# A change to a kernel

A Trainium2 kernel in Tile. Each change is traced through the code before it is run; then its result is given, and at the end why.

## The inputs

From the reference program:

~~~python
D_MODEL = 1024
BATCH = 1
SEQ = 256
DEPTH = 2
GRID_W = 64
ROPE_THETA = 10000.0
EPS = 1e-6
Q_BLOCK = 128
MLA_HEADS = 8
MLA_Q_LORA = 256
MLA_KV_LORA = 128
MLA_NOPE = 64
MLA_ROPE = 32
MLA_V = 64
MLA_QK = MLA_NOPE + MLA_ROPE
GQA_HEADS = 8
GQA_KV_HEADS = 2
GQA_HEAD_DIM = 64
POOL_WINDOWS = (2, 4, 8, 16)
POOL_GROUPS = 4
POOL_GROUP = 128
POOL_WIDTH = POOL_GROUPS * POOL_GROUP
N_BRANCH = 3
MLA_OUT = MLA_HEADS * MLA_V
GQA_OUT = GQA_HEADS * GQA_HEAD_DIM
D_FF = 2816
CONV_W = 3
IN_SIZES = (MLA_Q_LORA, MLA_KV_LORA, MLA_ROPE,
            GQA_HEADS * GQA_HEAD_DIM, GQA_KV_HEADS * GQA_HEAD_DIM, GQA_KV_HEADS * GQA_HEAD_DIM,
            POOL_WIDTH, N_BRANCH * D_MODEL)
IN_WIDTH = (MLA_Q_LORA + MLA_KV_LORA + MLA_ROPE
            + (GQA_HEADS + 2 * GQA_KV_HEADS) * GQA_HEAD_DIM
            + POOL_WIDTH + N_BRANCH * D_MODEL)
PLE_DIM = 256
HEAD_DIM = 64
DIFF_HEADS = 4
DSA_HEADS = 8
IDX_HEADS = 8
IDX_DIM = 64
TOPK_MAX = 256
N_GROUPS = 4
D_EXPERT = 256
def setup_inputs(seed=0):
    out = dict(first_inputs(seed))
    for name, value in second_inputs(seed + 1).items():
        if name != "x":
            out[name + "_2"] = value
    return out
def setup_inputs(seed=0):
    import zlib
    import numpy as np
    out = dict(_drawn_inputs(seed))
    spreads = {}
    factors = {'mla_q_norm_g': 2.944,
     'mla_q_head_g': 2.921,
     'mla_k_head_g': 2.713,
     'gqa_q_head_g': 3.018,
     'gqa_k_head_g': 2.96,
     'ffn_conv_b': 2.801,
     'diff_subln_g_2': 8.0,
     'ln1_g_2': 2.866,
     'ln1_b_2': 2.937,
     'b_route_group_2': 8.0,
     'b_route_expert_2': 8.0,
     'ln2_g_2': 3.539,
     'ln2_b_2': 3.038}
    for name, (base, spread) in spreads.items():
        noise = np.random.default_rng([zlib.crc32(name.encode()), seed]).standard_normal(out[name].shape)
        drawn = base * np.exp(spread * noise) if base else spread * noise
        out[name] = __import__('jax').numpy.asarray(drawn.astype(out[name].dtype))
    for name, factor in factors.items():
        out[name] = (out[name] * factor).astype(out[name].dtype)
    return out
~~~

## The kernel

This version passes the check below. Parts that the changes do not touch are left out, as marked.

~~~python
import math
from contextlib import ExitStack, nullcontext
import numpy as np
import concourse.bass as bass
import concourse.tile as tile
from concourse import mybir
F32 = mybir.dt.float32
F32R = mybir.dt.float32r
I32 = mybir.dt.int32
AF = mybir.ActivationFunctionType
ALU = mybir.AluOpType
AX = mybir.AxisListType
PSUM = bass.MemoryType.PSUM
P = 128
S = 256
# ... lines 16 to 22 left out
CAP = 32
# ... lines 24 to 27 left out
T_AN, T_FN, T_PS, T_CW, T_CB, T_QN, T_KVN, T_SUB, T_LG, T_LB = 0, 8, 16, 20, 152, 196, 198, 199, 200, 208
# ... lines 29 to 43 left out
class Merge:
# ... lines 45 to 47 left out
    def gate(self, b, cb):
        def f():
            net = self.net
            g = self.g[b, cb] = net.big([P, 4, S], name="gate")
# ... lines 52 to 55 left out
    def add(self, b, cb):
        def f():
# ... lines 58 to 60 left out
            first, last = b == self.order[0], b == self.order[-1]
            if first:
                self.m[cb] = net.big([P, 4, S], name="m")
            if last and self.parts is None:
                self.parts = net.new_h()
            def done(j, ps):
                g = self.g[b, cb][:, 2 * j:2 * j + 2]
                m = self.m[cb][:, 2 * j:2 * j + 2]
                if first:
                    nc.vector.scalar_tensor_tensor(m, g, 1.0, ps, op0=ALU.add, op1=ALU.mult)
                    return
                u = net.t2([P, 2, S])
                nc.vector.scalar_tensor_tensor(u, g, 1.0, ps, op0=ALU.add, op1=ALU.mult)
                nc.gpsimd.tensor_add(m, m, u)
                if last:
# ... lines 76 to 80 left out
class Net:
    def __init__(self, ctx, tc, ins, out, ring=6, hl=4, nb4=13, dbg=None):
        self.tc, self.nc, self.i, self.out, self.dbg = tc, tc.nc, ins, out, dbg or {}
        pool = lambda name, bufs, **k: ctx.enter_context(tc.tile_pool(name=name, bufs=bufs, **k))
        self.cp = pool("cp", 1)
        self.ring = pool("ring", ring)
        self.hl = pool("hl", hl)
        self.b4 = pool("b4", nb4)
# ... lines 89 to 91 left out
        self.acc = pool("acc", 4, space=PSUM)
# ... lines 93 to 99 left out
    def nm(self, s):
        self.n += 1
        return f"{s}_{self.n}"
    def big(self, shape, dt=F32, name="b"):
        return self.b4.tile(shape, dt, tag="b4", name=self.nm(name))
    def tmp(self, tag, shape, dt=F32, bufs=None):
        return self.tp.tile(shape, dt, tag=tag, name=self.nm(tag), **({"bufs": bufs} if bufs else {}))
# ... lines 107 to 112 left out
    def pacc(self):
        return self.acc.tile([P, 512], F32, tag="acc", name=self.nm("acc"))
    def pw(self):
        return self.w.tile([P, 512], F32, tag="w", name=self.nm("w"))
    def load_raw(self, src, shape):
        t = self.ring.tile([P, 2048], F32, tag="ring", name=self.nm("ring"))
# ... lines 119 to 131 left out
        at = (l * cols + c0) * rows + k0 * P * n
# ... lines 133 to 140 left out
    def unit(self, src):
# ... lines 142 to 145 left out
        step = -(-a // -(-a * per // 1024))
        for k in range(0, a, step):
            m = min(step, a - k)
# ... lines 149 to 153 left out
    def mm3(self, out, a, b, start, stop):
        mm = self.nc.tensor.matmul
        mm(out, a[0], b[0], start=start, stop=False)
        mm(out, a[0], b[1], start=False, stop=False)
        mm(out, a[1], b[0], start=False, stop=stop)
# ... lines 159 to 162 left out
    def proj_tok(self, xs, w, nk, c0, n, done):
        acc = [self.pacc() for _ in range(2)]
        step = min(4, nk)
        for k0 in range(0, nk, step):
            u = self.unit((w, k0, step, c0, n))
            for t in range(2):
                for k in range(step):
                    self.mm3(acc[t][:, :n], xs(k0 + k, t), u[k], k0 + k == 0, k0 + k == nk - 1)
        self.flush()
        for t in range(2):
            done(t, acc[t])
    def proj_feat(self, x, w, nk, c0, done):
        n = 2048 // nk
        for c in range(0, 512, n):
            u = self.unit((w, 0, nk, c0 + c, n))
            for j in range(n // 256):
                ps = self.pacc()
# ... lines 180 to 182 left out
    def feat_pair(self, ps, x, u, c, cut=1):
        n = S // cut
        for t in range(cut):
            for f in range(2):
                for k in range(len(u)):
                    wt = [part[:, c + f * P:c + (f + 1) * P] for part in u[k]]
                    self.mm3(ps[:, f * S + t * n:f * S + (t + 1) * n], wt, [v[:, t * n:(t + 1) * n] for v in x(k)],
                             k == 0, k == len(u) - 1)
    def proj_full(self, xs, srcs, nu, done):
        acc = [[self.pacc() for _ in range(2)] for _ in range(2)]
        for i in range(nu - 2):
            self.full_step(acc, xs, srcs, [i], nu)
        self.full_step(acc, xs, srcs, [nu - 2, nu - 1], nu)
        for t in range(2):
            for c in range(2):
                done(t, c, acc[t][c])
    def full_step(self, acc, xs, srcs, steps, nu):
        us = [self.unit(srcs(i)) for i in steps]
        for t in range(2):
            for i, u in zip(steps, us):
                for c in range(2):
                    for k in range(2):
                        wt = [part[:, c * 512:(c + 1) * 512] for part in u[k]]
                        self.mm3(acc[t][c], xs(2 * i + k, t), wt, i == 0 and k == 0, i == nu - 1 and k == 1)
    def to_parts(self, hh, ll, ps, scale=None):
        nc = self.nc
        if scale is None:
# ... lines 210 to 222 left out
    def transpose_x(self, src, gcol=None):
        nc = self.nc
        hh, ll = self.new_h()
        for t in range(2):
            sl = slice(t * P, (t + 1) * P)
            for j in range(2):
                ps = self.pw().rearrange("p (a b) -> p a b", a=4)
# ... lines 230 to 232 left out
                if gcol is None:
# ... lines 234 to 238 left out
    def rms_transpose(self, gcol):
        nc = self.nc
        xn = []
        for t in range(2):
# ... lines 243 to 247 left out
            with self.tc.issue_after(self.last_pow) if t else nullcontext():
                nc.gpsimd.tensor_scalar(rs, ss[:, 0:1], ss[:, 1:2], D * EPS, op0=ALU.add, op1=ALU.add)
            self.last_pow = nc.gpsimd.tensor_tensor(rs, rs, self.half[:, :1], op=ALU.pow).ins
            v = self.big([P, D], name="xn")
# ... lines 252 to 278 left out
    def softmax_T(self, lq, rk, scale, mask=None):
        nc = self.nc
        ps = self.pw()
        nk = [P, S] if mask is not None else [S, S]
# ... lines 283 to 289 left out
        if mask is None:
# ... lines 291 to 293 left out
        else:
            src = self.t2([P, 512])
            for t in range(2):
                sl = slice(off[t], off[t] + nk[t])
                nc.vector.tensor_tensor_reduce(src[:, sl], ps[:, sl], mask[:, sl], 1.0, -3e38, ALU.add, ALU.max,
                                               mx[:, t:t + 1])
            nc.vector.tensor_scalar(nm, mx, -scale, None, op0=ALU.mult)
        for t in range(2):
            sl = slice(off[t], off[t] + nk[t])
            sc = scale if mask is not None else scale[:, t:t + 1]
# ... lines 304 to 312 left out
    def probs_T(self, pr, causal):
        nc = self.nc
        ps = self.pw()
# ... lines 316 to 328 left out
    def rsqrt(self, dst, src, eps):
        nc = self.nc
        nc.gpsimd.tensor_scalar(dst, src, eps, None, op0=ALU.add)
# ... lines 332 to 338 left out
    def pair_out(self, pts, vs, causal, hh, ll):
        nc = self.nc
        ps = self.pw()
# ... lines 342 to 350 left out
    def weave(*gens):
        seqs = [list(g) for g in gens]
        order = sorted(((i + 0.5) / len(s), n, i) for n, s in enumerate(seqs) for i in range(len(s)))
        for _, n, i in order:
            seqs[n][i]()
    def first_layer(self, l):
# ... lines 357 to 371 left out
        with self.tc.issue_after(self.last_pow):
# ... lines 373 to 380 left out
        def rope(dst, src, tab, t, nh, half, bt, add):
# ... lines 382 to 386 left out
            add(dst, dst, bt)
# ... lines 388 to 390 left out
        pq, pkv = self.pw(), self.pw()
# ... lines 392 to 410 left out
        cH = self.big([P, 3, S], F32R, "cH")
        cL = self.big([P, 3, S], F32R, "cL")
# ... lines 413 to 418 left out
        gqT = self.big([P, 4, S], name="gqT")
# ... lines 420 to 426 left out
        def gqa_q(t, ps):
# ... lines 428 to 438 left out
            def f():
                tr = self.pw()
# ... lines 441 to 444 left out
        def gqa_kv(t, ps):
# ... lines 446 to 455 left out
            def f():
                tr = self.pw()
# ... lines 458 to 464 left out
        qT = [self.big([96, 4, S], name="qT") for _ in range(2)]
        kT = [self.big([96, 4, S], name="kT") for _ in range(2)]
        vm = self.big([P, 2, 8, 64], name="vm")
        def head_T(dst, src, t):
            def f():
                tr = self.pw()
# ... lines 471 to 484 left out
        def kv_half(t, hf, ps):
# ... lines 486 to 490 left out
            nc.vector.tensor_scalar(s4, s4, ss[:, t, 2:3], 96 * EPS, op0=ALU.add, op1=ALU.add)
# ... lines 492 to 497 left out
        def up(w, nk, k0, n, fn):
            u = self.unit((w, 0, nk, 0, 2 * n))
            acc = {}
            for t in range(2):
                for hf in range(2):
                    ps = acc[t, hf] = self.pacc()
# ... lines 504 to 507 left out
            for (t, hf), ps in acc.items():
# ... lines 509 to 511 left out
        pa = self.big([P, 4, 272], name="pa")
# ... lines 513 to 518 left out
        def pool_branch():
            po.extend(self.big([P, 4, S], F32R, "po") for _ in range(2))
            pb = self.big([P, 4, 272], name="pb")
            pc = self.big([P, 3, 272], name="pc")
            add = nc.gpsimd.tensor_add
            add(pb[:, :, 1:272], pa[:, :, 0:271], pa[:, :, 1:272])
            add(pc[:, :, 2:271], pb[:, 1:, 1:270], pb[:, 1:, 3:272])
            add(pb[:, 2:, 4:269], pc[:, 1:, 2:267], pc[:, 1:, 6:271])
            add(pc[:, 2:, 8:265], pb[:, 3:, 4:261], pb[:, 3:, 12:269])
# ... lines 528 to 534 left out
            for j in range(2):
                ps = self.pw()
# ... lines 537 to 565 left out
        def alloc(parts, name):
            return lambda: parts.extend(self.big([P, 4, S], F32R, name) for _ in range(2))
# ... lines 568 to 573 left out
        self.weave([alloc(og, "og")] + [gqa_head(h) for h in range(8)],
                   [mg.gate(2, 1), pool_branch, mg.gate(1, 0), mg.add(2, 0), mg.add(2, 1)])
        self.weave([alloc(om, "om")] + [mla_head(h) for h in range(8)],
                   [mg.gate(1, 1), mg.add(1, 0), mg.add(1, 1), mg.gate(0, 0), mg.gate(0, 1)])
        mg.add(0, 0)()
        mg.add(0, 1)()
# ... lines 580 to 584 left out
    def residual(self, mh, ml, w, alpha):
        nc = self.nc
        def done(t, cb, ps):
            xv = self.x[:, t, cb * 512:(cb + 1) * 512]
            if alpha is None:
                nc.vector.tensor_add(xv, xv, ps)
            else:
                nc.vector.scalar_tensor_tensor(xv, xv, alpha, ps, op0=ALU.mult, op1=ALU.add)
        self.proj_full(lambda k, t: (mh[:, k, t * P:(t + 1) * P], ml[:, k, t * P:(t + 1) * P]),
                       lambda u: (w, 2 * u, 2, 0, D), 4, done)
    def ffn(self, l):
# ... lines 596 to 601 left out
        acc = [[self.pacc() for _ in range(2)] for _ in range(2)]
        parts = {}
        def up(j):
            ps = []
            for g in range(2):
                u = self.unit((w_up, 0, 8, g * DFF + j * 256, 256))
                ps.append(self.pw())
                self.feat_pair(ps[g], lambda k: (hh[:, k], ll[:, k]), u, 0)
            cv = [self.t2([P, 2, S]) for _ in range(2)]
            for g in range(2):
# ... lines 612 to 616 left out
                for f in range(2):
                    o, u = cv[g][:, f], ps[g][:, f * S:(f + 1) * S]
                    nc.vector.scalar_tensor_tensor(o[:, 1:], u[:, :S - 1], tap(0, f), o[:, 1:], op0=ALU.mult, op1=ALU.add)
                    nc.vector.scalar_tensor_tensor(o[:, :S - 1], u[:, 1:], tap(2, f), o[:, :S - 1], op0=ALU.mult,
                                                   op1=ALU.add)
            nc.scalar.activation(cv[0], cv[0], AF.Silu)
            nc.gpsimd.tensor_mul(cv[0], cv[0], cv[1])
            a = self.big([P, 2, 2, S], F32R, "a")
            nc.scalar.copy(a[:, 0], cv[0])
            self.mark = nc.vector.tensor_sub(a[:, 1], cv[0], a[:, 0].bitcast(F32)).ins
            parts[j] = a
        def down(*js):
# ... lines 629 to 631 left out
            self.full_step(acc, xs, lambda j: (w_dn, 2 * j, 2, 0, D), js, nb)
        for j in range(nb):
            up(j)
            if 0 < j < nb - 1:
                down(j - 1)
        down(nb - 2, nb - 1)
        for t in range(2):
            for cb in range(2):
                xv = self.x[:, t, cb * 512:(cb + 1) * 512]
                nc.vector.tensor_add(xv, xv, acc[t][cb])
# ... lines 642 to 648 left out
    def rotations(self):
# ... lines 650 to 653 left out
        with self.tc.issue_after(self.mark):
# ... lines 655 to 659 left out
        nc.vector.tensor_scalar(k, a, 1 / (2 * math.pi), magic, op0=ALU.mult, op1=ALU.add)
        nc.vector.tensor_scalar(k, k, -magic, None, op0=ALU.add)
        c1 = 6.28125
        c2 = float(np.float32(2 * math.pi - c1).view(np.int32) & ~0xFFF)
        c2 = float(np.array(int(c2), np.int32).view(np.float32))
        c3 = 2 * math.pi - c1 - c2
        for cc in (c1, c2, c3):
            nc.vector.scalar_tensor_tensor(a, k, -cc, a, op0=ALU.mult, op1=ALU.add)
# ... lines 668 to 670 left out
        nc.vector.tensor_scalar(b, b, -1.0, math.pi / 2, op0=ALU.mult, op1=ALU.add)
# ... lines 672 to 677 left out
        with self.tc.issue_after(self.last_pow):
# ... lines 679 to 681 left out
    def second_layer(self, l, out=None):
# ... lines 683 to 700 left out
        nc.gpsimd.tensor_scalar(nlam, nlam, -lam_init, None, op0=ALU.add)
# ... lines 702 to 709 left out
        iq = [self.big([P, 10, 64], name="iq") for _ in range(2)]
        iw = self.tmp("iw", [P, 2, 8], bufs=1)
        iqT = self.big([P, 4, S], name="iqT")
# ... lines 713 to 715 left out
        def idx_b(t, ps):
# ... lines 717 to 719 left out
            def f():
                tr, tk = self.pw(), self.pw()
# ... lines 722 to 731 left out
        def idx_scores(t):
            def f():
                n = P * (t + 1)
                sc = score[:, sls[t]]
                for j in range(4):
                    b, hs = 64 * (j % 2), (2 * (j // 2), 2 * (j // 2) + 1)
                    ps = self.pw()[:, :2 * n]
# ... lines 739 to 743 left out
                    for m, h in enumerate(hs):
                        nc.vector.scalar_tensor_tensor(sc, r[:, m * n:(m + 1) * n],
                                                       iw[:, t, 2 * h + j % 2:2 * h + j % 2 + 1],
                                                       cm[:, sls[t]] if j + m == 0 else sc, op0=ALU.mult, op1=ALU.add)
# ... lines 748 to 760 left out
        def heads_T(name, c0):
            dst = self.big([P, 4, S], name=name)
            def done(t, ps):
# ... lines 764 to 766 left out
                def f():
                    tr = self.pw()
# ... lines 769 to 774 left out
        def values(name, c0):
            dst = self.big([P, 2, 512], name=name)
# ... lines 777 to 787 left out
        def alloc(parts, name):
            return lambda: parts.extend(self.big([P, 4, S], F32R, name) for _ in range(2))
        def diff_head(h):
            def f():
# ... lines 792 to 800 left out
                for t in range(2):
                    nc.vector.scalar_tensor_tensor(pr[0][:, sls[t]], pr[1][:, sls[t]], r[:, t:t + 1], pr[0][:, sls[t]],
                                                   op0=ALU.mult, op1=ALU.add)
                pt = self.probs_T(pr[0], True)
                ps = self.pw()
                vv = lambda k: T["dv"][:, k, h * P:(h + 1) * P]
                nc.tensor.matmul(ps[:, :P], pt[:, :P], vv(0), start=True, stop=True)
                nc.tensor.matmul(ps[:, P:S], pt[:, P:S], vv(0), start=True, stop=False)
                nc.tensor.matmul(ps[:, P:S], pt[:, S:S + P], vv(1), start=False, stop=True)
                ss = self.tmp("dss", [P, 2], bufs=2)
                rs = self.tmp("drs", [P, 2], bufs=2)
                o = self.t2([P, S])
                for t in range(2):
                    nc.scalar.activation(o[:, t * P:(t + 1) * P], ps[:, t * P:(t + 1) * P], AF.Square,
                                         accum_out=ss[:, t:t + 1])
                nc.vector.scalar_tensor_tensor(rs, su[0], 128 * LN_EPS, su[0], op0=ALU.mult, op1=ALU.mult)
                nc.vector.tensor_add(ss, ss, rs)
                nc.gpsimd.tensor_tensor(rs, ss, self.half[:, :2], op=ALU.pow)
                for t in range(2):
                    nc.vector.tensor_scalar(o[:, t * P:(t + 1) * P], ps[:, t * P:(t + 1) * P], rs[:, t:t + 1], None,
                                            op0=ALU.mult)
                tr = self.pw()
                for t in range(2):
                    nc.tensor.transpose(tr[:, t * P:(t + 1) * P], o[:, t * P:(t + 1) * P], self.ident)
                self.to_parts(ya[0][:, h], ya[1][:, h], tr[:, :S], self.gsub[:, l])
            return f
        def dsa_head(h):
            def f():
                b, j = 64 * (h % 2), h // 2
                pr, su = self.softmax_T(lambda t: T["sq"][b:b + 64, j, t * P:(t + 1) * P],
                                        lambda n: T["sk"][b:b + 64, j, :n], 0.125, mb)
                self.normalise(pr, su, True)
                self.pts[h % 2] = self.probs_T(pr, True)
                if h % 2:
                    self.pair_out(self.pts, [lambda k, n=n: T["sv"][:, k, 64 * n:64 * n + 64] for n in (h - 1, h)],
                                  True, yb[0][:, j], yb[1][:, j])
            return f
        mg = Merge(self, xf, w_in, 3656, [(("w_branch_diff_2", l), ya), (("w_branch_dsa_2", l), yb)], (0, 1))
        self.weave([alloc(ya, "ya")] + [diff_head(h) for h in range(4)] + [topk(1)],
                   [late(heads_T, "sq", 1536), late(heads_T, "sk", 2048), late(values, "sv", 2560), mg.gate(0, 0)])
        self.weave([alloc(yb, "yb")] + [dsa_head(h) for h in range(8)],
                   [mg.gate(0, 1), mg.add(0, 0), mg.add(0, 1), mg.gate(1, 0), mg.gate(1, 1)])
        mg.add(1, 0)()
        mg.add(1, 1)()
        w_out = ("w_out_2", l)
        self.load_ahead([(w_out, k, 2, 0, D) for k in range(0, 8, 2)])
        self.early, self.slot = [], 0
        self.early = [self.weights(src) for src in [self.gate_embed(l)[:, 2 * n * D:2 * (n + 1) * D] for n in range(2)]
                      + [self.expert("gate", l, 0)]]
        self.residual(*mg.parts, w_out, ALPHA)
        self.dump("sr", l, self.x)
        nxt = [(("w_in_2", l + 1), k0, 4, c0, n) for c0, n in ((3072, 320), (3392, 264), (0, 512)) for k0 in (0, 4)][:5]
        self.experts(l, rows, lambda: self.load_ahead(nxt) if l + 1 < DEPTH else None)
        self.layer_norm(l, out)
    def norm_rows(self):
        r = self.ln_rows = self.cp.tile([8 * DEPTH, 512], F32, name="ln_rows")
# ... lines 857 to 864 stand in the diff
        return ps
    def moments(self, t):
        nc = self.nc
        st = self.tmp("st", [P, 2, 6], bufs=2)
        mv = self.tmp("mv", [P, 2], bufs=2)
        rs = self.tmp("lrs", [P, 1], bufs=2)
        for n in range(2):
            nc.vector.bn_stats(st[:, n], self.x[:, t, n * 512:(n + 1) * 512])
        nc.vector.bn_aggr(mv, st.rearrange("p a b -> p (a b)"))
        self.rsqrt(rs, mv[:, 1:2], LN_EPS)
# ... lines 875 to 881 stand in the diff
                sl = slice(h * 512, (h + 1) * 512)
                x = self.x[:, t, sl]
                nc.vector.scalar_tensor_tensor(x, x, mu, gb[h], op0=ALU.subtract, op1=ALU.mult)
                nc.vector.scalar_tensor_tensor(x, x, rs, gb[2 + h], op0=ALU.mult, op1=ALU.add)
                if out is not None:
                    nc.sync.dma_start(out[0, t * P:(t + 1) * P, sl], x)
    def experts(self, l, rows, ahead):
        nc, i = self.nc, self.i
        c = self.c
        v3 = lambda ap, a: ap.rearrange("p (a b) -> p a b", a=a)
        ft = self.ft[:, l]
        gain = lambda k: (ft[:, T_LG + k:T_LG + k + 1], ft[:, T_LB + k:T_LB + k + 1])
        wr = self.t2([P, 8, 64])
        nc.sync.dma_start(wr, i["wr"][l].rearrange("(p c) f -> p c f", p=P))
        z = [self.big([P, 8, P], name="z") for _ in range(2)]
        xr = [self.big([P, 4, S], name="xr") for _ in range(2)]
        lg, pick, m8, wk = (self.small([P, 2, 64])[:, :, :40] for _ in range(4))
        nc.gpsimd.memset(lg[:, :, 32:40], NEG)
        nc.gpsimd.memset(pick, 3e38)
        le = lg[:, :, :32].rearrange("p t (g e) -> p t g e", g=4)
        row = lambda a, t, g: a[:, t, 8 * g:8 * g + 8]
        e8, el, sel, w2 = (self.tmp(n, [P, 2, 8], bufs=1) for n in ("re8", "rel", "rsel", "rw2"))
        oh = self.tmp("roh", [P, 2, 4], bufs=1)
        sm, den = (self.tmp(n, [P, 2], bufs=1) for n in ("rsm", "rden"))
        pr4 = self.small([P, 2, 4, 8])
        nmx = self.tmp("rnm", [P, 2, 2], bufs=1)
        mask, place, cnt, comb = (self.small([P, 2, 32]) for _ in range(4))
        oneh = [self.big([P, 32, CAP], name="oneh") for _ in range(2)]
        for t in range(2):
            mu, rs = self.moments(t)
            xv = self.x[:, t].rearrange("q (p c) -> q c p", c=8)
            for n in range(2):
                nc.vector.tensor_scalar(z[t][:, 4 * n:4 * n + 4], xv[:, 4 * n:4 * n + 4], mu, rs, op0=ALU.subtract,
                                        op1=ALU.mult)
        turned, logits = [None, None], []
        for t in range(2):
            sl = slice(t * P, (t + 1) * P)
            for j in range(2):
                ps = self.pw()
                for a in range(4):
                    turned[t] = nc.tensor.transpose(ps[:, a * P:(a + 1) * P], z[t][:, 4 * j + a], self.ident).ins
                for a in range(4):
                    self.affine(j, xr[j][:, a, sl], ps[:, a * P:(a + 1) * P], *gain(4 * j + a))
        for t in range(2):
            sl = slice(t * P, (t + 1) * P)
            ps = self.pw()
            for k in range(8):
                nc.tensor.matmul(ps[:, :64], xr[k // 4][:, k % 4, sl], wr[:, k], start=k == 0, stop=k == 7)
            logits.append(ps)
        masked = None
        for t in range(2):
            with self.tc.issue_after(masked) if t else nullcontext():
                nc.vector.tensor_add(lg[:, t, :36], logits[t][:, :36], rows[:, R_BR:R_BR + 36])
            for g in (4, 0, 1, 2, 3):
                nc.vector.max(row(m8, t, g), row(lg, t, g))
            nc.vector.tensor_copy(pick[:, t, 32:33], m8[:, t, 32:33])
            nc.vector.tensor_copy(v3(pick[:, t, :32], 4)[:, :, :2], v3(m8[:, t, :32], 4)[:, :, :2])
            for g in (4, 0, 1, 2, 3):
                nc.vector.match_replace(out=row(wk, t, g), in_to_replace=row(pick, t, g), in_values=row(lg, t, g),
                                        imm_value=-3e38)
                if g == 4:
                    nc.vector.tensor_scalar(oh[:, t], wk[:, t, 32:36], -2e38, None, op0=ALU.is_lt)
            masked = nc.vector.scalar_tensor_tensor(v3(mask[:, t], 4), v3(wk[:, t, :32], 4), -2e38,
                                                    oh[:, t, :, None].to_broadcast([P, 4, 8]), op0=ALU.is_lt,
                                                    op1=ALU.mult).ins
        for t in range(2):
            masked = nc.vector.tensor_scalar(place[:, t], mask[:, t], -1e4, 1e4, op0=ALU.mult, op1=ALU.add).ins
        for t in range(2):
            ps = self.pw()
            nc.tensor.matmul(ps[:, :32], c[:, C_TRI:C_TRI + P], mask[:, t], start=True, stop=True)
            self.counted = nc.tensor.matmul(ps[:, 32:64], self.ones, mask[:, t], start=True, stop=True).ins
            if t:
                nc.vector.tensor_add(place[:, 1], place[:, 1], cnt[:, 0])
            with self.tc.issue_after(masked):
                nc.vector.tensor_add(place[:, t], place[:, t], ps[:, :32])
            nc.vector.tensor_copy(cnt[:, t], ps[:, 32:64])
            placed = self.one_hot(oneh[t], place[:, t], 0, 4)
        with self.tc.issue_after(placed):
            for t in range(2):
                placed = self.one_hot(oneh[t], place[:, t], 4, 32)
        ohb = oh[:, :, :, None].to_broadcast([P, 2, 4, 8])
        nc.vector.tensor_mul(pr4, le, ohb)
        nc.vector.reduce_sum(el, pr4.rearrange("p t g e -> p t e g"), axis=AX.X)
        nc.vector.reduce_sum(sel, mask.rearrange("p t (g e) -> p t e g", g=4), axis=AX.X)
        nc.vector.reduce_max(nmx[:, 1], el, axis=AX.X)
        nc.gpsimd.tensor_scalar(nmx[:, 0], m8[:, :, 32], -1.0, None, op0=ALU.mult)
        nc.gpsimd.tensor_scalar(nmx[:, 1], nmx[:, 1], -1.0, None, op0=ALU.mult)
        for t in range(2):
            nc.scalar.activation(e8[:, t, :4], lg[:, t, 32:36], AF.Exp, bias=nmx[:, 0, t:t + 1], accum_out=sm[:, t:t + 1])
            nc.scalar.activation(e8[:, t], el[:, t], AF.Exp, bias=nmx[:, 1, t:t + 1])
        nc.gpsimd.tensor_mul(w2, sel, e8)
        nc.vector.reduce_sum(den, w2, axis=AX.X)
        nc.vector.tensor_mul(den, den, sm)
        nc.vector.reciprocal(den, den)
        nc.gpsimd.tensor_mul(w2, w2, den[:, :, None].to_broadcast([P, 2, 8]))
        for t in range(2):
            nc.gpsimd.tensor_mul(v3(comb[:, t], 4), oh[:, t, :, None].to_broadcast([P, 4, 8]),
                                 w2[:, t, None, :].to_broadcast([P, 4, 8]))
        nc.gpsimd.tensor_add(cnt[:, 0], cnt[:, 0], cnt[:, 1])
        mx = self.tmp("emx", [P, 1], bufs=1)
        nc.vector.reduce_max(mx, cnt[:, 0], axis=AX.X)
        over = self.tmp("over", [P, 7], bufs=1)
        nc.vector.tensor_scalar(over, c[:, C_THR:C_THR + 7], mx, None, op0=ALU.is_lt)
        nc.vector.reduce_sum(mx, over, axis=AX.X)
        more = self.tmp("more", [P, 1], I32, bufs=1)
        nc.vector.tensor_copy(more, mx)
        def keep(after):
            for h in range(2):
                with self.tc.issue_after(after):
                    g1, b1 = (self.spread(l, 0, r, h) for r in range(2))
                for t in range(2):
                    x = self.x[:, t, h * 512:(h + 1) * 512]
# ... lines 994 to 1009 stand in the diff
        else:
            self.last_affine = self.nc.vector.tensor_scalar(dst, src, scale, offset, op0=ALU.mult, op1=ALU.add).ins
    def one_hot(self, out, place, a=0, b=32):
        n = b - a
        return self.nc.vector.tensor_tensor(out[:, a:b], self.c[:, None, C_IOTA:C_IOTA + CAP].to_broadcast([P, n, CAP]),
                                            place[:, a:b, None].to_broadcast([P, n, CAP]), op=ALU.is_equal).ins
    def weights(self, src, bare=False):
        if self.early:
            return self.early.pop(0)
        n = self.slot if self.slot < 3 else (self.slot - 3) % (self.n_ring + self.n_hl + 2) + 3
        self.slot += 1
        if n < 2:
            parts = [self.big([P, D], name="we") for _ in range(2)]
        elif n == 2:
            parts = [self.t2([P, 512]) for _ in range(4)]
        elif n < 3 + self.n_ring:
            parts = [self.ring.tile([P, 2 * D], F32, tag="ring", name=self.nm("we"))]
        elif n < 3 + self.n_ring + self.n_hl:
            parts = [self.hl.tile([P, 2 * D], F32, tag="HL", name=self.nm("we"))]
        else:
            parts = [self.xp.tile([P, 2 * D], F32, tag=("hH", "hL")[n - 3 - self.n_ring - self.n_hl], name=self.nm("we"))]
        if bare:
            return parts[0], [parts[0][:, q:q + 512] for q in range(0, 2 * D, 512)]
        return self.quarters(parts, src)
    def spare(self, src, bare=False):
        return self.quarters([self.hl.tile([P, 2 * D], F32, tag="HL", name=self.nm("we"))], src)
    def quarters(self, parts, src):
        out, n = [], 2 * D // len(parts)
        for j, t in enumerate(parts):
            self.nc.sync.dma_start(t, src[:, j * n:(j + 1) * n])
            out += [t[:, q:q + 512] for q in range(0, n, 512)]
        return out
    def expert(self, w, l, e):
# ... lines 1043 to 1053 stand in the diff
                ps = self.pw()
                ks = range(per * j, per * j + per)
                for a, k in enumerate(ks):
                    for t in range(2):
                        mm(ps[:, a * n:(a + 1) * n], z[t][:, k], flat(oneh[t])[:, pair * S + lo:pair * S + lo + n],
                           start=t == 0, stop=t == 1)
                for a, k in enumerate(ks):
# ... lines 1061 to 1079 stand in the diff
                xg = pair_tiles()
                gather(xg, g // 2 + 1, 0, S)
            sil = self.t2([P, S])
            hid = self.t2([P, 2, P])
# ... lines 1084 to 1090 stand in the diff
                nc.tensor.transpose(tr[:, j * P:(j + 1) * P], hid[:, j], self.ident)
            for t in range(2):
                nc.tensor.transpose(tr[:, S + t * P:S + (t + 1) * P], flat(oneh[t])[:, g * P:(g + 1) * P], self.ident)
            hs = self.t2([P, 512])
            self.evac(hs, tr)
            ps = self.pw()
            for t in range(2):
                mm(ps[:, :4], flat(oneh[t])[:, g * P:(g + 1) * P], comb[:, t, 4 * g:4 * g + 4], start=t == 0, stop=t == 1)
            own = self.tmp("own", [P, 4], bufs=2)
# ... lines 1100 to 1108 stand in the diff
                        nc.sync.dma_start(v.rearrange("p (c f) -> p c f", c=2)[:, :, n * 512:(n + 1) * 512],
                                          src[:, :, n * 512:(n + 1) * 512])
                wd = [q for _, q in wd]
            y = self.big([P, D], name="y")
            def down(n):
                pd = self.pw()
                sl = slice(n * 512, (n + 1) * 512)
                for j in range(2):
                    for e in range(4):
                        mm(pd[32 * e:32 * e + 32], hs[:, j * P + 32 * e:j * P + 32 * e + 32], wd[e][2 * j + n],
                           start=j == 0, stop=j == 1, tile_position=(0, 32 * e))
                if n == 0:
                    nc.scalar.activation(y[:, sl], pd, AF.Identity, scale=sw)
                else:
                    nc.vector.tensor_scalar(y[:, sl], pd, sw, None, op0=ALU.mult)
            def scatter(t, n):
                sl = slice(n * 512, (n + 1) * 512)
                pb = self.pw()
# ... lines 1127 to 1133 stand in the diff
                for t in range(2):
                    scatter(t, 1)
            else:
                down(1)
# ... lines 1138 to 1155 stand in the diff
            x0(0, 0)
            x0(0, 1, (0,))
        with self.tc.issue_after(self.counted):
            x0(0, 1, (1,))
        after = yield
        for t, ks in ((0, (2, 3)), (1, range(4))):
            with self.tc.issue_after(after):
                for k in ks:
                    x0(t, k)
            after = yield
        for n in range(2, 4):
            w = self.weights(src[:, 2 * n * D:2 * (n + 1) * D])
            for k in range(2 * n, 2 * n + 2):
                for t in range(2):
                    step(t, k, xr[1][:, k % 4], w, k % 2, 7)
            yield
        pT = self.t2([P, 2, S])
        nc.sync.dma_start(pT, i["pT"][l].rearrange("(p c) t -> p c t", p=P))
        tg = [self.big([P, D], name="tg") for _ in range(2)]
        sl = lambda h: slice(h * 512, (h + 1) * 512)
        for t in range(2):
            for h in range(2):
# ... lines 1178 to 1193 stand in the diff
    f = np.float32
    c = np.zeros((P, C_N), f)
    p = np.arange(P)
    c[:, C_ID:C_ID + P] = np.eye(P)
    tri = np.where(p[None, :] <= p[:, None], 0.0, NEG).astype(f)
    c[:, C_CM:C_CM + P] = tri
    c[:, C_CM + 2 * P:C_CM + 3 * P] = tri
    c[:, C_TRI:C_TRI + P] = p[:, None] < p[None, :]
    c[:, C_IOTA:C_IOTA + 32] = np.arange(32)
    c[:, C_OWN:C_OWN + 4] = p[:, None] // CAP == np.arange(4)
    c[:, C_THR:C_THR + 7] = CAP * np.arange(1, 8)
    t = np.arange(S)
    for cc, cs, rot in ((C_CCM, C_SSM, 32), (C_CCG, C_SSG, 64)):
        n = rot // 4
        inv = (f(10000.0) ** (-np.arange(n, dtype=f) / f(n))).astype(f)
        ang = np.concatenate([(t // 64).astype(f)[:, None] * inv, (t % 64).astype(f)[:, None] * inv], -1)
        co, si = np.cos(ang).astype(f), np.sin(ang).astype(f)
        lay = lambda a: a.reshape(2, P, rot).transpose(1, 0, 2).reshape(P, 2 * rot)
        c[:, cc:cc + 2 * rot] = lay(np.concatenate([co, co], -1))
        c[:, cs:cs + 2 * rot] = lay(np.concatenate([-si, si], -1))
    inv = (f(1.0) / f(500000.0) ** (np.arange(0, 16, 2, dtype=f) / f(16))).astype(f)
    c[:, C_INVF:C_INVF + 16] = np.concatenate([inv, inv])
    for g, w in enumerate((2, 4, 8, 16)):
        n = np.clip(t + w - w // 2, 0, S) - np.clip(t - w // 2, 0, S)
        e = (f(w) / n.astype(f)).astype(f)
        c[:, C_EDGE + 16 * g:C_EDGE + 16 * g + 16] = np.concatenate([e[:8], e[-8:]])[None]
    return c
def _blocks(name, w):
    rows, cols = WIDE[name]
    assert w.shape == (DEPTH, rows, cols) and sum(b[1] for b in BLOCKS[name]) == cols
    out = []
    for l in range(DEPTH):
        for c0, n, nk in BLOCKS[name]:
            out.append(w[l, :, c0:c0 + n].reshape(-1, nk, P, n).transpose(0, 2, 1, 3).reshape(-1))
    return np.concatenate(out)
def _arrays(inputs):
    g = {n: np.asarray(v) for n, v in inputs.items()}
    a = {n: g[n] for n in _WEIGHTS + _LN}
    a |= {n: _blocks(n, g[n]) for n in WIDE}
    L = DEPTH
    cols = lambda v: v.reshape(L, -1, P).transpose(0, 2, 1)
    a["ft"] = np.concatenate(
        [cols(g["attn_norm_g"]), cols(g["ffn_norm_g"]), cols(g["pool_scale"]),
         cols(g["ffn_conv_w"].reshape(L, -1)), cols(g["ffn_conv_b"]), cols(g["mla_q_norm_g"]),
         cols(g["mla_kv_norm_g"]), cols(g["diff_subln_g_2"]),
         g["ln1_g_2"].reshape(L, P, 8), g["ln1_b_2"].reshape(L, P, 8)], -1)
    swap = lambda v: np.concatenate([v[:, v.shape[1] // 2:], v[:, :v.shape[1] // 2]], -1)
    qh, kh, gq, gk = g["mla_q_head_g"], g["mla_k_head_g"], g["gqa_q_head_g"], g["gqa_k_head_g"]
    a["rows"] = np.concatenate(
        [qh, swap(qh[:, 64:]), kh, swap(kh[:, 64:]), gq, swap(gq), gk, swap(gk),
         g["diff_lambda_2"].reshape(L, 256), g["b_route_expert_2"], g["b_route_group_2"]], -1)
    a["wr"] = np.concatenate([g["w_route_expert_2"], g["w_route_group_2"],
                              np.zeros((L, D, 28), g["w_route_group_2"].dtype)], -1)
    a["pT"] = g["p_2"][:, 0].transpose(0, 2, 1)
    a["pos"] = g["positions_2"][0].reshape(2, P).T
    a["const"] = _constants()
    return {n: np.ascontiguousarray(v) for n, v in a.items()}
def program(tc, ins, out, dbg=None):
    with ExitStack() as ctx:
        net = Net(ctx, tc, ins, out, dbg=dbg)
# ... lines 1254 to 1260 left out
def kernel(**inputs):
# ... lines 1262 to 1265 left out
    ins = {n: nc.dram_tensor(f"in_{n}", a.shape, mybir.dt.from_np(a.dtype), kind="ExternalInput").ap()
           for n, a in arrays.items()}
    out = nc.dram_tensor("out_x", (1, S, D), F32, kind="ExternalOutput").ap()
    with tile.TileContext(nc) as tc:
        program(tc, ins, out)
    r = run_bass_kernel_spmd(nc, [{f"in_{n}": a for n, a in arrays.items()}], core_ids=[0])
    return r.results[0]["out_x"]
~~~

## The check

Each version is built for the chip and then run in the instruction-level simulator with its race detector on. The run must end, and the outputs must be finite and agree with the reference within bounds. A version can fail by a data race, a semaphore race, a deadlock, NaN or inf, wrong values, a read of memory that it has not written, or a refusal by the build. The simulator fills memory that was never written with NaN and refuses most reads of bytes that still belong to an earlier tile. Tile gives a tile its slot at its first write; tiles of one tag take their slots in the order in which the code first writes them, while other ready work may be reordered; a deadlock over slots is found when the kernel is built.

## Change 1, to the kernel above

~~~diff
--- before.py
+++ after.py
@@ -857,8 +857,8 @@
         for j, n in enumerate(("ln1_g", "ln1_b", "ln2_g", "ln2_b")):
             n_rows = 2 * DEPTH
             self.nc.sync.dma_start(r[j * n_rows:(j + 1) * n_rows], self.i[f"{n}_2"].rearrange("l (a n) -> (l a) n", a=2))
-    def spread(self, l, norm, which, h):
-        ps = self.pw()
+    def spread(self, l, norm, which, h, ps=None):
+        ps = self.pw() if ps is None else ps
         r = (2 * norm + which) * 2 * DEPTH + 2 * l + h
         n = 8 * DEPTH
         self.nc.tensor.matmul(ps, self.ident[:n, r:r + 1].to_broadcast([n, P]), self.ln_rows, start=True, stop=True)
@@ -875,7 +875,7 @@
         return mv[:, 0:1], rs
     def layer_norm(self, l, out=None):
         nc = self.nc
-        gb = [self.spread(l, 1, r // 2, r % 2) for r in range(4)]
+        gb = self.gb
         for t in range(2):
             mu, rs = self.moments(t)
             for h in range(2):
@@ -994,16 +994,17 @@
                     zv = z[t].rearrange("q c p -> q p c")[:, 64 * h:64 * h + 64]
                     nc.vector.scalar_tensor_tensor(v3(x, 64), zv, ALPHA, v3(g1, 64), op0=ALU.mult, op1=ALU.mult)
                     nc.vector.scalar_tensor_tensor(x, b1, ALPHA, x, op0=ALU.mult, op1=ALU.add)
-        self.expert_pass(l, z, oneh, comb, gain, self.weights, keep, self.embed(l, xr, turned[0]))
+        def overflow():
+            n = nc.values_load(more[0:1, 0:1], min_val=0, max_val=7)
+            with self.tc.If(n > 0):
+                with self.tc.For_i(0, n, 1):
+                    nc.vector.tensor_scalar(place, place, -float(CAP), None, op0=ALU.add)
+                    again = [self.big([P, 32, CAP], name="oneh") for _ in range(2)]
+                    for t in range(2):
+                        self.one_hot(again[t], place[:, t])
+                    self.expert_pass(l, z, again, comb, gain, self.spare)
+        self.expert_pass(l, z, oneh, comb, gain, self.weights, (keep, self.embed(l, xr, turned[0]), overflow))
         ahead()
-        n = nc.values_load(more[0:1, 0:1], min_val=0, max_val=7)
-        with self.tc.If(n > 0):
-            with self.tc.For_i(0, n, 1):
-                nc.vector.tensor_scalar(place, place, -float(CAP), None, op0=ALU.add)
-                again = [self.big([P, 32, CAP], name="oneh") for _ in range(2)]
-                for t in range(2):
-                    self.one_hot(again[t], place[:, t])
-                self.expert_pass(l, z, again, comb, gain, self.spare)
     def affine(self, j, dst, src, scale, offset):
         if j % 2 == 0:
             self.nc.scalar.activation(dst, src, AF.Identity, scale=scale, bias=offset)
@@ -1043,11 +1044,12 @@
         return self.i[f"w_exp_{w}_2"][l, e // 8, e % 8].rearrange("(p c) f -> p (c f)", p=P)
     def gate_embed(self, l):
         return self.i["w_ple_gate_2"][l].rearrange("(p c) f -> p (c f)", p=P)
-    def expert_pass(self, l, z, oneh, comb, gain, weights, keep=None, embed=None):
+    def expert_pass(self, l, z, oneh, comb, gain, weights, main=None):
         nc = self.nc
         mm = nc.tensor.matmul
         flat = lambda ap: ap.rearrange("p a b -> p (a b)")
         pair_tiles = lambda: [self.big([P, 4, S], name="xg") for _ in range(2)]
+        keep, embed, overflow = main or (None,) * 3
         def gather(xg, pair, lo, n):
             per = 512 // n
             for j in range(8 // per):
@@ -1061,19 +1063,29 @@
                     self.affine(j, xg[k // 4][:, k % 4, lo:lo + n], ps[:, a * n:(a + 1) * n], *gain(k))
         xg = pair_tiles()
         gather(xg, 0, 0, P)
-        if embed is not None:
+        if main:
             next(embed)
         for g in range(8):
+            final = main and g == 7
+            if final:
+                overflow()
             ps = self.pw()
             h0 = (g % 2) * P
+            last = None
             for m, w in enumerate(("gate", "up")):
                 wt = [weights(self.expert(w, l, 4 * g + e)) for e in range(4)]
                 for k in range(8):
                     for e in range(4):
-                        last = mm(ps[32 * e:32 * e + 32, m * S:(m + 1) * S],
-                                  xg[k // 4][:, k % 4, h0 + 32 * e:h0 + 32 * e + 32],
-                                  wt[e][k // 2][:, k % 2 * S:(k % 2 + 1) * S], start=k == 0, stop=k == 7,
-                                  tile_position=(0, 32 * e)).ins
+                        if final and m and k == 0 and e == 3:
+                            last = embed.send(last)
+                        with self.tc.issue_after(last) if final and m and k == 0 and e == 3 else nullcontext():
+                            last = mm(ps[32 * e:32 * e + 32, m * S:(m + 1) * S],
+                                      xg[k // 4][:, k % 4, h0 + 32 * e:h0 + 32 * e + 32],
+                                      wt[e][k // 2][:, k % 2 * S:(k % 2 + 1) * S], start=k == 0, stop=k == 7,
+                                      tile_position=(0, 32 * e)).ins
+            if final:
+                with self.tc.issue_after(last):
+                    self.gb = [self.spread(l, 1, r // 2, r % 2, self.pacc()) for r in range(4)]
             if g == 0:
                 gather(xg, 0, P, P)
             elif g % 2 and g < 7:
@@ -1084,7 +1096,7 @@
             nc.scalar.activation(sil, ps[:, :S], AF.Silu)
             nc.vector.tensor_mul(hid, sil.rearrange("s (p c) -> s c p", c=2),
                                  ps[:, S:].rearrange("s (p c) -> s c p", c=2))
-            if g == 0 and keep is not None:
+            if main and g == 0:
                 keep(last)
             tr = self.pw()
             for j in range(2):
@@ -1100,9 +1112,8 @@
             sw = self.tmp("sw", [P, 1], bufs=2)
             nc.vector.tensor_mul(own, ps[:, :4], self.c[:, C_OWN:C_OWN + 4])
             nc.vector.reduce_sum(sw, own, axis=AX.X)
-            halves = keep is not None and g == 7
-            wd = [weights(self.expert("down", l, 4 * g + e), halves) for e in range(4)]
-            if halves:
+            wd = [weights(self.expert("down", l, 4 * g + e), final) for e in range(4)]
+            if final:
                 for n in range(2):
                     for e, (v, _) in enumerate(wd):
                         src = self.expert("down", l, 4 * g + e).rearrange("p (c f) -> p c f", c=2)
@@ -1127,7 +1138,7 @@
                 mm(pb, hs[:, S + t * P:S + (t + 1) * P], y[:, sl], start=True, stop=True)
                 nc.vector.tensor_add(self.x[:, t, sl], self.x[:, t, sl], pb)
             down(0)
-            if halves:
+            if final:
                 for t in range(2):
                     scatter(t, 0)
                 down(1)
@@ -1138,18 +1149,16 @@
                 for t in range(2):
                     for n in range(2):
                         scatter(t, n)
-            if embed is not None:
-                try:
-                    embed.send(last)
-                except StopIteration:
-                    embed = None
+            if main and g < 6:
+                embed.send(last)
     def embed(self, l, xr, turned):
         nc, i = self.nc, self.i
         src = self.gate_embed(l)
         acc = {(t, h): self.pacc() for t in range(2) for h in range(2)}
         def step(t, n, lhs, w, a, last, hs=(0, 1)):
             for h in hs:
-                nc.tensor.matmul(acc[t, h], lhs[:, t * P:(t + 1) * P], w[2 * a + h], start=n == 0, stop=n == last)
+                m = nc.tensor.matmul(acc[t, h], lhs[:, t * P:(t + 1) * P], w[2 * a + h], start=n == 0, stop=n == last)
+            return m.ins
         w = [self.weights(src[:, 2 * n * D:2 * (n + 1) * D]) for n in range(2)]
         x0 = lambda t, k, hs=(0, 1): step(t, k, xr[0][:, k], w[k // 2], k % 2, 7, hs)
         with self.tc.issue_after(turned):
@@ -1178,16 +1187,20 @@
                 v = tg[t][:, sl(h)]
                 nc.scalar.activation(v, acc[t, h], AF.Tanh, scale=0.5)
                 nc.gpsimd.tensor_scalar(v, v, 0.5, 0.5, op0=ALU.mult, op1=ALU.add)
+        yield
         w = self.weights(i["w_ple_2"][l].rearrange("(p c) f -> p (c f)", p=P))
+        after = yield
         acc = {(t, h): self.pacc() for t in range(2) for h in range(2)}
-        for k in range(2):
-            for t in range(2):
-                step(t, k, pT[:, k], w, k, 1)
+        with self.tc.issue_after(after):
+            for k in range(2):
+                for t in range(2):
+                    last = step(t, k, pT[:, k], w, k, 1)
         for t in range(2):
             for h in range(2):
                 v, x = tg[t][:, sl(h)], self.x[:, t, sl(h)]
                 nc.vector.tensor_mul(v, v, acc[t, h])
                 nc.gpsimd.tensor_add(x, x, v)
+        yield last
 _WEIGHTS = ["x", "pool_w", "w_exp_gate_2", "w_exp_up_2", "w_exp_down_2", "w_ple_2", "w_ple_gate_2"]
 _LN = ["ln1_g_2", "ln1_b_2", "ln2_g_2", "ln2_b_2"]
 def _constants():
~~~

### Trace

1. The diff, hunk by hunk.
- `spread`: optional `ps`, so the broadcast matmul can land in tag "acc" (4 slots) instead of "w".
- `layer_norm`: `gb` becomes `self.gb`.
- `experts`: the `If`/`For_i` block moves into `overflow()`; `ahead()` now follows the whole pass. Touches `place`, `more`, tags "b4", "HL", "w".
- `expert_pass` head: `main` carries `keep`, `embed`, `overflow`.
- Group loop: at g = 7, `overflow()` runs first, `embed.send` is called inside the "up" matmuls, and four `spread` calls go to "acc".
- `keep` test and `halves` are renamed to `main` and `final`.
- Loop tail: `embed.send(last)` only for g < 6.
- `embed`: `step` returns its matmul; three new yields; the `w_ple_2` load is split from its matmuls. Touches `tg`, `pT`, "acc", `self.x`.

2. Do the yields match the sends? Yields: Y1 `after = yield`, Y2 and Y3 in the `t, ks` loop, Y4 and Y5 in `range(2, 4)`, Y6 after the Tanh block, Y7 after the `w_ple_2` load, Y8 `yield last`. `next(embed)` reaches Y1. Sends at g = 0 to 5 reach Y2 to Y7. The send at g = 7, m = 1, k = 0, e = 3 reaches Y8. Seven sends meet seven yields, so no `StopIteration` is raised. Nested passes have `main=None`, which makes `final` None, so they neither send nor recurse.

3. Do the embed matmuls damage the open "up" groups? These write `ps` from `self.pw()`; the embed matmuls write four `pacc()` tiles, and two live tiles never share a bank. The Trainium skill, "PSUM — Partial Sum Buffer", limits a start flag's clearing to the output's bank and written quadrants. Each expert e writes `ps[32 * e:32 * e + 32]`, quadrant e, and its `start=k == 0` comes before its k = 1 to 7. The groups stay intact. `issue_after(last)` points at earlier-traced TensorE instructions, so these edges form no cycle.

4. Tag "acc", four slots. The first embed set is released by the Tanh reads at the end of g = 4. The second set is written at g = 7 and released by `tensor_mul(v, v, acc[t, h])`, which needs only `tg` and those matmuls. The `gb` set is then written and read in `layer_norm`. Nothing between calls `pacc()`: `down` and `scatter` use `pw()`, and the overflow block already lies behind. Each slot is freed by instructions traced before its next writer.

5. Who writes `gb`, and is it the right data? `spread(l, 1, r // 2, r % 2, ...)` has the same arguments and fills all `[P, 512]` with `start=True, stop=True`. `experts(l, ...)` sets it directly before `layer_norm(l, out)`. The two `scalar_tensor_tensor` lines each have one PSUM tensor input, which VectorE allows.

6. Does the moved overflow spoil data for group 7? It rewrites `place`, but the main `oneh` were built earlier and the loop builds `again`. `z` and `comb` are only read. The main `xg` for pair 3 was gathered at g = 5; the nested pass takes its own `pair_tiles()`. `keep` rewrote `self.x` at g = 0, and all later updates are additions, so only the summation order moves. `ahead()` now follows the block.

7. Tag "b4" across the block, 13 slots. Before the change, only `z` (2) stayed live across the `If`. Now the tiles read after it are `z` no longer outside (the last gather is at g = 5) but inside the loop (2), `oneh` (2), `xg` (2) and `tg` (2, written at g = 4, read at g = 7): 8 slots. `xr` ends at Y5. Inside the loop `again` takes 2: 10. At nested g = 1, `xg = pair_tiles()` is gathered after the old pair's last matmul, so the old pair can be released first; `y` takes 1. The minimum is 8 + 2 + 2 + 1 = 13, equal to `nb4=13`. It fits with none to spare, provided no weight tile sits in "b4".

8. Where does the `w_ple_2` tile sit across the block? `weights` pops `self.early` first. `early` is built with slots 0, 1, 2: two gate-embed loads (4 "b4" tiles) and expert gate 0 (t2), released by g = 1 at the latest. Afterwards n = (slot − 3) mod (n_ring + n_hl + 2) + 3, never below 3, so no later weight is in "b4". Count of calls from slot 3: `next(embed)` pops two early entries. g = 0 makes 12 calls, one popped: slots 3 to 13. g = 1: 14 to 25. g = 2: 26 to 37, embed 38. g = 3: 39 to 50, embed 51. g = 4: 52 to 63. g = 5: 64 to 75, and `w_ple_2` is slot 76. With the defaults ring = 6 and hl = 4 the modulus is 12: 73 mod 12 = 1, n = 4, a "ring" tile. The assignment of `n_ring` and `n_hl` is left out; the defaults are the printed values.

9. Can holding that ring tile block g = 6? g = 6 takes slots 77 to 88, residues 2 to 11, 0, 1. Gate experts: residues 2 to 5, four ring tiles, plus the held one: 5 of 6. Up experts: residues 6 to 9, four "HL". Down experts: residues 10, 11 ("hH", "hL"), 0, 1 (ring). The gate tiles are released after the gate matmuls, so the two ring tiles for down find slots: held 1 + 2. No wait reaches forward to g = 7.

10. The nested pass uses `spare`, tag "HL", four slots, and needs four at once in `wt`. Is any "HL" tile live across the block? The g = 6 up tiles are last read in g = 6. The g = 7 weights, slots 89 onward, are traced after `overflow()`; its gate tiles are residues 2 to 5, ring. Its up tiles, "HL", are first written in code order after the block's tiles of that tag. All four are free. At g = 7 ring holds `w_ple_2` plus four gate tiles, 5 of 6, and the embed matmuls release the held one before down needs residues 0 and 1.

11. `pT` from `t2`. Written at g = 4, it is now held through g = 5, g = 6 and the block. A group holds `sil` and `hid`, then `hs` after `sil` is dead: at most three with `pT` as a minimum, `hid` being read into `tr` before `hs` is written. The `bufs` of `t2` is left out, but `[self.t2([P, 512]) for _ in range(4)]` in `weights` has four live at once, so at least four slots exist. Tag "w": `ps = self.pw()` follows `overflow()`, so no such tile spans the block.

12. Ordering on `self.x`. The GpSimd `tensor_add(x, x, v)` and VectorE `scatter` adds touch the same SBUF slices; Tile generates the waits from tile access history. `more` is written before the pass, so `values_load` has its writer.

13. Weighing. No printed line yields a race, an unwritten read or a wrong value. The riskiest point is slot pressure across the `If`: "b4" needs exactly 13 of 13, closed by `nb4=13`, and "HL" needs four, closed by slot 76 landing in "ring". Both have little margin, so a slot deadlock at build is the leading alternative. The forecast is a pass.

Verdict before the run: it passes the check (chance of passing: 66 in 100).

### Result

The version deadlocked.

~~~text
DeadlockException: Deadlock detected!
Tile oneh_1848_12323 (needed by I-12309, BassTileConditionalBlock from kernel.py::999) is waiting for a slot of tag 'b4' of pool 'b4' (bufs=13); only 8 of that tag's slots are held (by oneh_1603_10955, oneh_1604_10956, tg_1785_11973, tg_1786_11974, xg_1796_12064, xg_1797_12065, z_1582_10932, z_1583_10933), but this control-flow block can't start until as many are free as its body uses.
Tile we_2117_13721 (needed by I-13725, InstDMACopy from kernel.py::1120) is waiting for a slot of tag 'ring' of pool 'ring' (bufs=6); all of that tag's slots are held by we_1820_12153, we_2091_13592, we_2092_13594, we_2093_13596, we_2094_13598, we_2116_13720.
If the tiles on a line above must be live at the same time, raise bufs= for their tag or give some of them another tag.
  line 1282, in kernel: with tile.TileContext(nc) as tc:
~~~

## Trying a fix

At `tc.If`, eight of tag b4's 13 slots are held: `z`, `oneh`, `tg` and `xg`, two each. `overflow()` now runs before group 7, which still reads the last six. Five are free. The nested body names 18 tiles: two `again`, four `xg` pairs, eight `y`. In strict order five suffice, but the block wants what its body uses. The ring line follows: `we_1820`, likely `w_ple_2`, and group 7's weights wait behind the block. The repair must bound the body at five: one `xg` pair and one `y` per nested pass, each rewrite ordered by its readers. Raising `nb4` would need unprinted space. The same slip threatens t2, where `pT` now spans the block, so `sil`, `hid` and `hs` become fixed too.

~~~diff
--- before.py
+++ after.py
@@ -1051,4 +1051,7 @@
         pair_tiles = lambda: [self.big([P, 4, S], name="xg") for _ in range(2)]
         keep, embed, overflow = main or (None,) * 3
+        if not main:
+            sil, hid, hs = self.t2([P, S]), self.t2([P, 2, P]), self.t2([P, 512])
+            y = self.big([P, D], name="y")
         def gather(xg, pair, lo, n):
             per = 512 // n
@@ -1090,8 +1093,10 @@
                 gather(xg, 0, P, P)
             elif g % 2 and g < 7:
-                xg = pair_tiles()
+                if main:
+                    xg = pair_tiles()
                 gather(xg, g // 2 + 1, 0, S)
-            sil = self.t2([P, S])
-            hid = self.t2([P, 2, P])
+            if main:
+                sil = self.t2([P, S])
+                hid = self.t2([P, 2, P])
             nc.scalar.activation(sil, ps[:, :S], AF.Silu)
             nc.vector.tensor_mul(hid, sil.rearrange("s (p c) -> s c p", c=2),
@@ -1104,5 +1109,6 @@
             for t in range(2):
                 nc.tensor.transpose(tr[:, S + t * P:S + (t + 1) * P], flat(oneh[t])[:, g * P:(g + 1) * P], self.ident)
-            hs = self.t2([P, 512])
+            if main:
+                hs = self.t2([P, 512])
             self.evac(hs, tr)
             ps = self.pw()
@@ -1121,5 +1127,6 @@
                                           src[:, :, n * 512:(n + 1) * 512])
                 wd = [q for _, q in wd]
-            y = self.big([P, D], name="y")
+            if main:
+                y = self.big([P, D], name="y")
             def down(n):
                 pd = self.pw()
~~~

The body now has exactly five b4 tiles, `again` 2, `xg` 2 and `y` 1, and 8 + 5 = 13 under any way of counting them. Each `gather` follows the last matmul on the old pair in code order, so reuse adds waits but no cycle. In t2 the body takes three beside `pT`, four likely being available. The risk is zero margin in b4, or another tag, such as HL, short across the block and hidden by this message. Chance of passing: 77 in 100.

The patched version passed the check.

The run confirms that bounding the nested body at five "b4" tiles and three "t2" tiles closes the deadlock; the patched version was not run on a chip. It cures the fault for the check and keeps the early block. It gives up overlap between nested groups in "b4" and "t2". That "t2" was at risk is a guess at its left-out `bufs`, and no run tested those hunks alone.

## Why change 1 failed

The rule comes from the message: the block "can't start until as many are free as its body uses", so the serial minimum of its body is not the measure. Before the change the block stood after `expert_pass` and `ahead()`, where the printed code holds only `z` in "b4". That left up to 11 slots free and protected these lines.

On a chip. The build stops while the instructions are being ordered, so no program exists and nothing reaches a chip.

The trace in hindsight. Step 7 listed the right holders, then closed wrongly: "The minimum is 8 + 2 + 2 + 1 = 13 … It fits with none to spare". It assumed, unchecked, that the block can start on the smallest serial count, with each new `xg` pair waiting for the old pair's release and one `y` at a time. The body names more than five: two `again`, four `xg` pairs and eight `y`. The patched version, which names only five such tiles, passes with the same eight held outside.

Step 13's "closed by `nb4=13`" is therefore false for the body as the change left it. The slot arithmetic of steps 8 to 10 agrees with the six ring holders.

To carry over. When a `tc.If`/`tc.For_i` block is moved into the middle of a pass, count per pool tag the tiles written before it and read in or after it, and compare the free slots with the number of tiles that the body names. A fit that rests on the body's serial minimum alone is not closed; it is closed where the body names no more tiles than there are free slots, or where all of the tag's slots are free at the block, as step 10 counts for "HL", or are held only by tiles that the body itself uses, as `z` was before the change.
